# A change to a kernel

A Trainium2 kernel in Tile for eight cores. Each change is traced through the code before it is run; then its result is given, and at the end why.

## The inputs

From the reference program:

~~~python
D_MODEL = 2048
BATCH = 1
SEQ = 512
DEPTH = 1
HEAD_DIM = 128
CONV_WIDTH = D_MODEL // 2
CONV_GROUPS = CONV_WIDTH // HEAD_DIM
DIL_PAIRS = ((128, 1), (512, 4), (2048, 16))
N_DIL = len(DIL_PAIRS)
HEADS_PER_DIL = (D_MODEL // 2) // HEAD_DIM
N_PAT_HEADS = N_DIL * HEADS_PER_DIL
ATTN_OUT_WIDTH = HEADS_PER_DIL * HEAD_DIM
MIX_WIDTH = CONV_WIDTH + ATTN_OUT_WIDTH
QKV_WIDTH = N_PAT_HEADS * HEAD_DIM
PROJ_WIDTH = 3 * CONV_WIDTH + 3 * QKV_WIDTH
SPLITS = [CONV_WIDTH, 2 * CONV_WIDTH, 3 * CONV_WIDTH,
          3 * CONV_WIDTH + QKV_WIDTH, 3 * CONV_WIDTH + 2 * QKV_WIDTH]
D_FF = 256 * (-(-(8 * D_MODEL) // (3 * 256)))
N_BUCKETS = 32
MAX_DISTANCE = 2048
BLK = 128
LN_EPS = 1e-5
ALPHA = (2 * DEPTH) ** 0.25
BETA = (8 * DEPTH) ** -0.25
kernel_name = "hybrid_conv_dilated_attn_deepnorm_layer"
_drawn_inputs = setup_float32
def setup_float32(seed: int = 0) -> dict:
    key = jax.random.key(0)
    ks = jax.random.split(key, 13)
    f32 = jnp.float32
    col_scale = jnp.concatenate([
        jnp.full((CONV_WIDTH,), BETA, f32),
        jnp.ones((2 * CONV_WIDTH + 2 * QKV_WIDTH,), f32),
        jnp.full((QKV_WIDTH,), BETA, f32)])
    return {
        "x": jax.random.normal(ks[0], (BATCH, SEQ, D_MODEL), f32),
        "w_in": jax.random.normal(ks[1], (DEPTH, D_MODEL, PROJ_WIDTH), f32) * (D_MODEL ** -0.5) * col_scale,
        "conv_mix_w": jax.random.normal(ks[2], (DEPTH, 3, CONV_WIDTH), f32) * (3 ** -0.5),
        "w_out": jax.random.normal(ks[3], (DEPTH, MIX_WIDTH, D_MODEL), f32) * (MIX_WIDTH ** -0.5) * BETA,
        "ln1_g": 1.0 + 0.02 * jax.random.normal(ks[4], (DEPTH, D_MODEL), f32),
        "ln1_b": 0.02 * jax.random.normal(ks[5], (DEPTH, D_MODEL), f32),
        "w_up": jax.random.normal(ks[6], (DEPTH, D_MODEL, 2 * D_FF), f32) * (D_MODEL ** -0.5) * BETA,
        "ffn_conv_w": jax.random.normal(ks[7], (DEPTH, 3, 2 * D_FF), f32) * (3 ** -0.5),
        "ffn_conv_b": 0.02 * jax.random.normal(ks[8], (DEPTH, 2 * D_FF), f32),
        "w_down": jax.random.normal(ks[9], (DEPTH, D_FF, D_MODEL), f32) * (D_FF ** -0.5) * BETA,
        "ln2_g": 1.0 + 0.02 * jax.random.normal(ks[10], (DEPTH, D_MODEL), f32),
        "ln2_b": 0.02 * jax.random.normal(ks[11], (DEPTH, D_MODEL), f32),
        "rel_bias": 0.2 * jax.random.normal(ks[12], (N_BUCKETS, N_PAT_HEADS), f32),
    }
def setup_float32(seed=0):
    import zlib
    import numpy as np
    out = dict(_drawn_inputs(seed))
    spreads = {}
    factors = {'ln1_g': 7.775,
     'ln1_b': 7.433,
     'ffn_conv_b': 8.0,
     'ln2_g': 8.202,
     'ln2_b': 8.328,
     'rel_bias': 8.0}
    for name, (base, spread) in spreads.items():
        noise = np.random.default_rng([zlib.crc32(name.encode()), seed]).standard_normal(out[name].shape)
        drawn = base * np.exp(spread * noise) if base else spread * noise
        out[name] = __import__('jax').numpy.asarray(drawn.astype(out[name].dtype))
    for name, factor in factors.items():
        out[name] = (out[name] * factor).astype(out[name].dtype)
    return out
def setup_inputs():
    return {k: jnp.asarray(v).astype(jnp.bfloat16) for k, v in setup_float32(0).items()}
~~~

## The kernel

This version passes the check below.

~~~python
import math
import ml_dtypes
import numpy as np
import concourse.bass as bass
from concourse import mybir
from concourse.masks import make_identity
ALL = [list(range(8))]
BF = mybir.dt.bfloat16
F32 = mybir.dt.float32
ALU = mybir.AluOpType
ACT = mybir.ActivationFunctionType
AX = mybir.AxisListType
D = 2048
S = 512
HALF = 256
HD = 128
DILS = (1, 4, 16)
DFF = 5632
FC = DFF // 8
KT = D // 128
ALPHA = 2.0 ** 0.25
SCALE = HD ** -0.5
EPS = 1e-5
NEG = -1e30
def input_shard_spec():
    return {}
def _bucket(dist):
    n = np.maximum(dist, 1).astype(np.float32)
    large = 16 + (np.log(n / 16) / math.log(2048 / 16) * 16).astype(np.int32)
    large = np.minimum(large, 31)
    return np.where(dist < 16, dist, large).astype(np.int32)
def _bias_runs():
    runs = []
    for g, dil in enumerate(DILS):
        steps = np.arange(min(128, 511 // dil) + 1)
        b = _bucket(steps * dil)
        exact = -(-16 // dil)
        runs.append((g, 0, exact, slice(511 - (exact - 1) * dil, 512, dil)))
        for v in sorted(set(b[exact:])):
            ss = steps[exact:][b[exact:] == v]
            runs.append((g, int(v), 0, slice(511 - int(ss[-1]) * dil, 511 - int(ss[0]) * dil + 1, dil)))
    return runs
def kernel(tc, ins, outs):
    nc = tc.nc
    out = outs[0]
    x, w_in, w_up = ins["x"], ins["w_in"], ins["w_up"]
    pid = nc.sync.partition_id()
    gpid = nc.gpsimd.partition_id()
    ET = mybir.EngineType
    SYNC = mybir.DependencyInfo(mybir.DependencyClass.Sync, mybir.DependencyReason.DATA)
    def after(later, earlier):
        tc.add_manual_dep(later.ins, earlier.ins.name, SYNC, reason="paces the weight loads")
    bf16 = ml_dtypes.bfloat16
    p = np.arange(128)
    blk = ((p[:, None] // 8) == (p[None, :] // 8)).astype(np.float32) / D
    blk_d = nc.inline_tensor(blk, name="blk_c")
    pick_d = nc.inline_tensor((np.arange(135) == 8 * (p[:, None] % 16) + 7).astype(bf16), name="pick_c")
    scr = nc.dram_tensor("bias_scr", [3, 640], BF)
    O_WIN, O_XT, O_WUP, O_HT, O_R1, O_WOUT = 0, 49152, 65536, 110592, 126976, 143360
    O_STRIP = O_WOUT + 8192
    O_QK = O_STRIP + 3072
    O_V = O_QK + 6144
    O_CV = O_V + 3072
    O_Y = O_CV + 5152
    O_S = O_Y + 2048
    O_PART = O_S + 5120 + 2 * 2560 + 2560
    O_MISC = O_PART + 2 * 4096
    O_FF = O_QK + 1024
    O_UB = O_WOUT
    MAIN = O_MISC
    with (
        tc.sbuf_pool(name="main", bufs=1) as mp,
        tc.sbuf_pool(name="small", bufs=1) as sp,
        tc.psum_pool(name="ps", bufs=1) as pp,
        tc.manual_schedule(engines={ET.PE, ET.DVE, ET.Activation, ET.Pool, ET.SP}),
    ):
        def T(shape, dt, off, name):
            return mp.tile(shape, dt, name=name, offset=off)
        def psum(tag, shape=(128, 512), dt=F32):
            n = {"mm": 3, "s": 2, "pt": 1, "y": 1, "misc": 1}[tag]
            return pp.tile(list(shape), dt, tag=tag, bufs=n, name="ps_" + tag)
        loads = []
        def paced(dma, gate=None, us=2.9):
            ahead = 0.0
            for d, cost in reversed(loads):
                if ahead >= 2.5:
                    after(dma, d)
                    break
                ahead += cost
            if gate is not None:
                after(dma, gate)
            loads.append((dma, us))
        def wload(tile, base, k0=0, n=KT):
            return nc.sync.dma_start(
                tile[:, k0:k0 + n, :],
                w_in[0, k0 * 128:(k0 + n) * 128, bass.ds(pid * 128 + base, 128)].rearrange(
                    "(k p) c -> p k c", p=128
                ),
            )
        xs = [T([128, D], BF, O_WUP + 4096 * t, f"xs{t}") for t in range(4)]
        wq = [T([128, KT, 128], BF, O_WIN + 4096 * i, f"wq{i}") for i in range(6)]
        wv = T([128, 3, KT, 128], BF, O_WIN + 4096 * 6, "wv")
        wc = [T([128, KT, 128], BF, O_WIN + 4096 * (9 + i), f"wc{i}") for i in range(3)]
        ident = sp.tile([128, 128], BF, name="ident")
        make_identity(nc, ident[:])
        tbl = sp.tile([1, 3, 32], BF, name="tbl")
        with nc.allow_non_contiguous_dma(reason="96 table entries"):
            for g in range(3):
                nc.gpsimd.dma_start(
                    tbl[:, g, :], ins["rel_bias"][:, bass.ds(gpid + g * 8, 1)].rearrange("b o -> o b")
                )
        for t in range(3):
            nc.sync.dma_start(xs[t][:], x[0, t * 128:(t + 1) * 128, :])
        for k0 in range(0, KT, 4):
            loads.append((wload(wq[0], 3072, k0, 4), 0.73))
            if k0 < 8:
                half = slice(256 * k0, 256 * k0 + 1024)
                nc.sync.dma_start(xs[3][:, half], x[0, 384:512, half])
        for k0 in (0, 8):
            paced(wload(wq[1], 6144, k0, 8), us=1.46)
        for g in (1, 2):
            paced(wload(wq[2 * g][:], 3072 + g * 1024))
            paced(wload(wq[2 * g + 1][:], 6144 + g * 1024))
        for g in range(3):
            paced(wload(wv[:, g, :, :], 9216 + g * 1024))
        wv_last = loads[-1][0]
        for i in range(3):
            paced(wload(wc[i][:], 1024 * (0, 2, 1)[i]))
        blk_s = sp.tile([128, 128], F32, name="blk")
        GB = sp.tile([128, 4, 256], BF, name="GB")
        cwm = sp.tile([3, 128], BF, name="cwm")
        cwr = sp.tile([44, 128], BF, name="cwr")
        def col(tap, i):
            return 40 + tap if i == 5 else (5 * tap + i if i < 5 else 20 + 5 * tap + i - 6)
        def param_loads():
            nc.gpsimd.dma_start(cwm[:], ins["conv_mix_w"][0, :, bass.ds(gpid * 128, 128)])
            fw, fb = ins["ffn_conv_w"], ins["ffn_conv_b"]
            for part in range(2):
                base = part * DFF
                for t in range(3):
                    nc.gpsimd.dma_start(
                        cwr[20 * part + 5 * t:20 * part + 5 * t + 5, :],
                        fw[0, t, bass.ds(gpid * FC + base, 640)].rearrange("(i c) -> i c", c=128),
                    )
                nc.gpsimd.dma_start(
                    cwr[20 * part + 15:20 * part + 20, :],
                    fb[0, bass.ds(gpid * FC + base, 640)].rearrange("(i c) -> i c", c=128),
                )
                nc.gpsimd.dma_start(
                    cwr[40:43, 64 * part:64 * part + 64], fw[0, :, bass.ds(gpid * FC + base + 640, 64)]
                )
                nc.gpsimd.dma_start(
                    cwr[43:44, 64 * part:64 * part + 64], fb[0:1, bass.ds(gpid * FC + base + 640, 64)]
                )
            nc.gpsimd.dma_start(blk_s[:], blk_d[:, :])
            for i, n in enumerate(("ln1_g", "ln1_b", "ln2_g", "ln2_b")):
                gb = nc.gpsimd.dma_start(
                    GB[:, i, :], ins[n][0, :].rearrange("(c f) -> c f", c=8).unsqueeze(0).to_broadcast([16, 8, 256])
                )
                after(gb, wv_last)
        wout = T([128, 2, D], BF, O_WOUT, "wout")
        for i in range(2):
            paced(nc.sync.dma_start(wout[:, i, :], ins["w_out"][0, bass.ds(pid * 128 + 1024 * i, 128), :]), us=1.5)
        xres = [sp.tile([128, 256], BF, name=f"xres{t}") for t in range(4)]
        for t in range(4):
            paced(nc.sync.dma_start(
                xres[t][:], x[0, bass.ds(pid * 16 + t * 128, 16), :].rearrange("p (c f) -> (p c) f", c=8)
            ), us=0.2)
        xT = T([128, KT, S], BF, O_XT, "xT")
        qk = [T([128, S], BF, O_QK + 1024 * i, f"qk{i}") for i in range(6)]
        def xpose(t, *groups):
            for k0, n, tag, eng in groups:
                pt = psum(tag, (128, n, 128), BF)
                for j in range(n):
                    k = k0 + j
                    nc.tensor.transpose(pt[:, j, :], xs[t][:, k * 128:(k + 1) * 128], ident[:])
                eng(xT[:, k0:k0 + n, t * 128:(t + 1) * 128], pt[:])
        def reversed_tiles(tile, lo, hi):
            return tile[:, lo:hi].rearrange("d (t q) -> d t q", q=128)[:, :, ::-1]
        def evict_qk(i, ps):
            if i % 2 == 0:
                nc.scalar.mul(reversed_tiles(qk[i], 0, 512), ps[:].rearrange("d (t q) -> d t q", q=128), SCALE)
            else:
                nc.vector.tensor_copy(qk[i][:], ps[:])
        def proj_qk(i):
            ps = psum("mm")
            for k in range(KT):
                nc.tensor.matmul(ps[:], wq[i][:, k, :], xT[:, k, :], start=k == 0, stop=k == KT - 1)
            evict_qk(i, ps)
        warm = T([128, 256], BF, O_S + 7168, "warm")
        nc.vector.memset(warm[:], 0.0)
        def keep_warm(n):
            ps = psum("y", (128, 256))
            for _ in range(n):
                nc.tensor.matmul(ps[:], warm[:, 0:128], warm[:], start=True, stop=True)
        keep_warm(14)
        dve, act = nc.vector.tensor_copy, nc.scalar.copy
        xpose(0, (0, 8, "s", dve), (8, 5, "pt", act), (13, 3, "s", dve))
        xpose(1, (0, 8, "s", dve), (8, 5, "misc", act), (13, 3, "s", dve))
        xpose(2, (0, 4, "s", dve), (4, 5, "pt", act), (9, 7, "s", dve))
        ps_a, ps_b = psum("mm", (128, 384)), psum("mm", (128, 128))
        def first_q(ps, sl, k0):
            for k in range(k0, k0 + 4):
                nc.tensor.matmul(ps[:], wq[0][:, k, :], xT[:, k, sl], start=k == 0, stop=k == KT - 1)
        first_q(ps_a, slice(0, 384), 0)
        xpose(3, (0, 8, "s", dve))
        first_q(ps_a, slice(0, 384), 4)
        xpose(3, (8, 5, "misc", act), (13, 3, "s", dve))
        for k0 in (0, 4):
            first_q(ps_b, slice(384, 512), k0)
        for k0 in (8, 12):
            first_q(ps_a, slice(0, 384), k0)
            first_q(ps_b, slice(384, 512), k0)
        for ps, lo, hi in ((ps_a, 0, 384), (ps_b, 384, 512)):
            nc.scalar.mul(reversed_tiles(qk[0], lo, hi), ps[:].rearrange("d (t q) -> d t q", q=128), SCALE)
        bvec = T([1, 3, 640], BF, O_PART + 3840, "bvec")
        nc.vector.memset(bvec[:], NEG)
        for g, b, exact, sl in _bias_runs():
            if exact:
                dil = DILS[g]
                nc.vector.tensor_copy(bvec[:, g, sl], tbl[:, g, 0:(exact - 1) * dil + 1:dil][:, ::-1])
            else:
                n = (sl.stop - 1 - sl.start) // sl.step + 1
                nc.vector.tensor_copy(bvec[:, g, sl], tbl[:, g, b:b + 1].to_broadcast([1, n]))
        nc.gpsimd.dma_start(scr[:, :].unsqueeze(0), bvec[:])
        strips = T([128, 3, 512], BF, O_STRIP, "strips")
        nc.gpsimd.dma_start(strips[:], bass.AP(scr, 0, [[1, 128], [640, 3], [1, 512]]))
        param_loads()
        mhalf = sp.tile([128, 2], F32, name="mhalf")
        nc.gpsimd.memset(mhalf[:], -0.5)
        z_eps = [sp.tile([128, 257], F32, name=f"z_eps{i}") for i in range(2)]
        for z_ in z_eps:
            nc.gpsimd.memset(z_[:, 256:257], math.sqrt(256 * EPS))
        one_ = sp.tile([128, 1], F32, name="one_")
        proj_qk(1)
        proj_qk(2)
        proj_qk(3)
        proj_qk(4)
        proj_qk(5)
        cw = sp.tile([128, 47], F32, name="cw")
        def params():
            ps = psum("mm", (128, 48), BF)
            nc.tensor.transpose(ps[:, 0:44], cwr[:], ident[0:44, 0:44])
            nc.tensor.transpose(ps[:, 44:47], cwm[:], ident[0:3, 0:3])
            nc.vector.tensor_copy(cw[:], ps[:, 0:47])
        V = T([128, 4, 384], BF, O_V, "V")
        u_sb = T([128, S], BF, O_CV, "u_sb")
        tcv = T([128, S + 8], F32, O_CV + 1024, "tcv")
        ccv = T([128, S], F32, O_CV + 1024 + 2080, "ccv")
        yT = [T([128, S], BF, O_Y + 1024 * i, f"yT{i}") for i in range(2)]
        nc.vector.memset(tcv[:, 0:2], 0.0)
        def v_tile(t, g0=0, g1=3):
            n = 128 * (g1 - g0)
            ps = psum("mm", (128, n))
            for k in range(KT):
                nc.tensor.matmul(
                    ps[:], xT[:, k, t * 128:(t + 1) * 128], wv[:, g0:g1, k, :], start=k == 0, stop=k == KT - 1
                )
            nc.scalar.copy(V[:, t, 128 * g0:128 * g1], ps[:])
        def conv(i, h):
            lo, hi = h * HALF, (h + 1) * HALF
            ps = psum("mm")
            for k in range(KT):
                nc.tensor.matmul(ps[:, 0:HALF], wc[i][:, k, :], xT[:, k, lo:hi], start=k == 0, stop=k == KT - 1)
            if i == 0:
                nc.scalar.copy(u_sb[:, lo:hi], ps[:, 0:HALF])
            elif i == 1:
                nc.vector.tensor_tensor(tcv[:, 2 + lo:2 + hi], u_sb[:, lo:hi], ps[:, 0:HALF], ALU.mult)
                c_ = ccv[:, lo:hi]
                nc.scalar.activation(c_, tcv[:, lo:hi], ACT.Identity, scale=cw[:, 44:45])
                for tap in (1, 2):
                    nc.vector.scalar_tensor_tensor(
                        c_, tcv[:, lo + tap:hi + tap], cw[:, 44 + tap:45 + tap], c_, ALU.mult, ALU.add
                    )
            else:
                nc.vector.tensor_tensor(yT[0][:, lo:hi], ccv[:, lo:hi], ps[:, 0:HALF], ALU.mult)
        att = {}
        def scores(n):
            spans, off = [], 0
            for g in range(3):
                k0 = max(0, n - 1) if g == 0 else 0
                spans.append((g, k0, off))
                off += 128 * (n + 1 - k0)
            W = off
            s_sb = T([128, 1280], F32, O_WUP + 34816 + 5120 * (n % 2), f"s_sb{n}")
            for g, k0, o in spans:
                w = 128 * (n + 1 - k0)
                ps = psum((("pt", "misc", "mm" if n == 1 else "y") if n % 2 else ("s", "s", "y"))[g])
                nc.tensor.matmul(
                    ps[:, 0:w], qk[2 * g][:, n * 128:(n + 1) * 128], qk[2 * g + 1][:, k0 * 128:(n + 1) * 128],
                    start=True, stop=True,
                )
                nc.vector.tensor_tensor(s_sb[:, o:o + w], ps[:, 0:w], strips[:, g, 512 - w:512], ALU.add)
            att[n] = (s_sb, W, spans)
        def scores_max(n):
            s_sb, W, spans = att[n]
            st = sp.tile([128, 4], F32, tag="attst", bufs=2, name="attst")
            nc.vector.reduce_max(st[:, 0:1], s_sb[:, 0:W], axis=AX.X, negate=True)
            P = T([128, W], BF, O_S + (0, 768, 2304, 4352)[n], f"P{n}")
            att[n] = (P, [(g, k0 + j, o + 128 * j) for g, k0, o in spans for j in range(n + 1 - k0)], st, s_sb)
            if n < 3:
                exponent(n)
        def exponent(n):
            P, _, st, s_sb = att[n]
            nc.scalar.activation(P[:], s_sb[:, 0:P.shape[1]], ACT.Exp, bias=st[:, 0:1], accum_out=st[:, 1:2])
        def scaleP(n):
            P, blocks, st, _ = att[n]
            nc.vector.reciprocal(st[:, 2:3], st[:, 1:2])
            nc.vector.tensor_scalar(P[:], P[:], st[:, 2:3], None, ALU.mult)
        def probsT(n):
            P, blocks, _, _ = att[n]
            PT = T([128, 1280], BF, O_S + 6912 + 2560 * (n % 2), f"PT{n}")
            half = (len(blocks) + 1) // 2
            for b0, nb, tag in ((0, half, "pt"), (half, len(blocks) - half, "misc")):
                pt = psum(tag, (128, 1024), BF)
                for j in range(nb):
                    o = blocks[b0 + j][2]
                    nc.tensor.transpose(pt[:, j * 128:(j + 1) * 128], P[:, o:o + 128], ident[:])
                eng = nc.vector.tensor_copy if b0 == 0 else nc.scalar.copy
                eng(PT[:, b0 * 128:(b0 + nb) * 128], pt[:, 0:nb * 128])
            att[n] = (PT, blocks)
        def values(n):
            PT, blocks = att[n]
            py = psum("y", (128, 128))
            for i, (g, kb, o) in enumerate(blocks):
                nc.tensor.matmul(
                    py[:], V[:, kb, g * 128:(g + 1) * 128], PT[:, i * 128:(i + 1) * 128],
                    start=i == 0, stop=i == len(blocks) - 1,
                )
            nc.scalar.copy(reversed_tiles(yT[1], n * 128, (n + 1) * 128), py[:].unsqueeze(1))
        npart = [0]
        evicted = [None]
        def short_k(t, tags):
            pss = {}
            for c in range(4):
                pss[c] = psum(tags[c])
                lhs, rhs = down(c)[0]
                nc.tensor.matmul(pss[c][:], lhs[:, t * 128:(t + 1) * 128], rhs, start=True, stop=False)
            return pss
        def send_tile(cc, sem, recv, ops, t, late=False, fine=False, tags=None, on_act=False, begun=None):
            part = T([128, 8, 256], BF, O_PART + 4096 * (npart[0] % 2), f"part{npart[0]}")
            npart[0] += 1
            inc = 0
            pss = {} if begun is None else begun
            nk = len(ops(0))
            def mms(c, lo, hi):
                for j in range(lo, hi):
                    lhs, rhs = ops(c)[j]
                    nc.tensor.matmul(
                        pss[c][:], lhs[:, t * 128:(t + 1) * 128], rhs, start=j == 0, stop=j == nk - 1
                    )
            def evict(c):
                nonlocal inc
                dst = part[:, 2 * c:2 * c + 2, :].rearrange("p a b -> p (a b)")
                evicted[0] = (nc.scalar.copy if on_act or c % 2 == 0 else nc.vector.tensor_copy)(dst, pss[c][:])
                if fine:
                    for e in (2 * c, 2 * c + 1):
                        inc += cc.remote_dma_broadcast_einops(
                            recv[e:128:8, :, :], part[:, e, :], remote_sem=sem, rearrange="R (S p) f -> S p R f"
                        )
            done = [len(pss) // 4] * 4
            def upto(c, hi):
                if c not in pss:
                    pss[c] = psum(tags[c])
                mms(c, done[c], hi)
                done[c] = hi
            if late:
                for c in range(2):
                    upto(c, nk - 1)
                upto(2, done[2] + 1)
            for c in range(4):
                upto(c, nk)
                evict(c)
            if not fine:
                inc = cc.remote_dma_broadcast_einops(
                    recv[:], part[:], remote_sem=sem, rearrange="R (S p) c f -> S (p c) R f"
                )
            cc.wait_inc(sem, inc, acquire=[recv[:]])
        def send_last(cc, sems, recv, ops, t, hooks):
            part = T([128, 8, 256], BF, O_PART + 4096 * (npart[0] % 2), f"part{npart[0]}")
            npart[0] += 1
            waits = []
            tok = slice(t * 128, (t + 1) * 128)
            for es, tags in (((0, 2, 1, 3), ("y", "misc", "pt", "s")), ((4, 6, 5, 7), ("mm", "mm", "mm", "s"))):
                pss = {}
                def mms(e, lo, hi):
                    for j in range(lo, hi):
                        if (e, j) in hooks:
                            hooks[e, j]()
                        lhs, rhs = ops(e // 2)[j]
                        nc.tensor.matmul(
                            pss[e][:], lhs[:, tok], rhs[:, 256 * (e % 2):256 * (e % 2) + 256], start=j == 0, stop=j == 5
                        )
                for e, tag in zip(es, tags):
                    pss[e] = psum(tag, (128, 256))
                    mms(e, 0, 1)
                for e in es:
                    mms(e, 1, 6)
                    nc.scalar.copy(part[:, e, :], pss[e][:])
                    inc = cc.remote_dma_broadcast_einops(
                        recv[:, e, :], part[:, e, :], remote_sem=sems[e], rearrange="R (S p) f -> S (R p) f"
                    )
                    waits.append((e, inc))
            return waits
        def wait_pieces(cc, sems, recv, waits):
            for e, inc in waits:
                cc.wait_inc(sems[e], inc, acquire=[recv[:, e, :]])
        ln = {}
        stats = {}
        def norm_a(key, n, j, recv, resid):
            if j == 0:
                stats[key] = sp.tile([128, 5, n], F32, tag=f"lnst{n}", bufs=2, name="lnst")
            st = stats[key]
            z = sp.tile([128, 256], F32, tag="z", bufs=2, name="z")
            zz = sp.tile([128, 256], F32, tag="zz", bufs=2, name="zz")
            nc.vector.tensor_reduce(zz[:], recv[:].rearrange("p r f -> p f r"), AX.X, ALU.add)
            nc.vector.scalar_tensor_tensor(
                z[:], resid[:], ALPHA, zz[:], ALU.mult, ALU.add, accum_out=st[:, 0, j:j + 1]
            )
            zq = sp.tile([128, 257], F32, tag="zq", bufs=2, name="zq")
            nc.scalar.activation(zq[:, 0:256], z[:], ACT.Square, accum_out=st[:, 1, j:j + 1])
            ln[key, j] = z
        def norm_stats(st, pm, n):
            for j in range(n):
                nc.vector.tensor_scalar(st[:, 3, j:j + 1], pm[:, 0, j:j + 1], pm[:, 0, j:j + 1], None, ALU.mult)
            nc.vector.scalar_tensor_tensor(st[:, 4, :], pm[:, 1, :], EPS, st[:, 3, :], ALU.add, ALU.subtract)
            nc.vector.tensor_copy(st[:, 2, :], pm[:, 0, :])
            nc.gpsimd.tensor_tensor(st[:, 4, :], st[:, 4, :], mhalf[:, 0:n], ALU.pow)
        def norm_apply(st, zs, gi, outs_):
            zz = [sp.tile([128, 256], F32, tag="zz", bufs=2, name="zz") for _ in zs]
            for j, z in enumerate(zs):
                nc.vector.scalar_tensor_tensor(
                    zz[j][:], z[:], st[:, 2, j:j + 1], GB[:, gi, :], ALU.subtract, ALU.mult
                )
            for j in range(len(zs)):
                nc.vector.scalar_tensor_tensor(
                    outs_[j][:], zz[j][:], st[:, 4, j:j + 1], GB[:, gi + 1, :], ALU.mult, ALU.add
                )
        def norm_b(key, n, gi, outs_, tag="misc"):
            st = stats[key]
            pm = psum(tag, (128, 2, n))
            nc.tensor.matmul(pm[:], blk_s[:], st[:, 0:2, :], start=True, stop=True)
            norm_stats(st, pm, n)
            norm_apply(st, [ln[key, j] for j in range(n)], gi, outs_)
        def sum_last(recv):
            ps = psum("y", (128, 256))
            for i, e in enumerate(last_order):
                nc.tensor.matmul(ps[:], pick[:, 7 - e:135 - e], recv[:, e, :], start=i == 0, stop=i == 7)
            return ps
        def sum_dve(recv):
            zz = sp.tile([128, 256], F32, tag="zz", bufs=2, name="zz")
            nc.vector.tensor_reduce(zz[:], recv[:].rearrange("p r f -> p f r"), AX.X, ALU.add)
            return zz
        def quick_norm(total, z_eps, resid, gi, out_, split, tag="misc"):
            st, m2, sd, mean_ = (
                sp.tile([128, w], F32, tag=f"quick{i}", bufs=2, name=f"quick{i}") for i, w in enumerate((2, 1, 1, 1))
            )
            zq = sp.tile([128, 257], F32, tag="zq", bufs=2, name="zq")
            zz = sp.tile([128, 256], F32, tag="zz", bufs=2, name="zz")
            z = z_eps[:, 0:256]
            def sums():
                nc.vector.scalar_tensor_tensor(
                    z, resid[:], ALPHA, total[:], ALU.mult, ALU.add, accum_out=st[:, 0:1]
                )
                nc.vector.scalar_tensor_tensor(
                    zq[:], z_eps[:], 1.0, z_eps[:], ALU.mult, ALU.mult, accum_out=st[:, 1:2]
                )
            def rest():
                if split:
                    mean, sq = psum("misc", (128, 1)), psum("pt", (128, 1))
                    nc.tensor.matmul(mean[:], blk_s[:], st[:, 0:1], start=True, stop=True)
                    nc.tensor.matmul(sq[:], blk_s[:], st[:, 1:2], start=True, stop=True)
                    mean, sq = mean[:], sq[:]
                else:
                    pm = psum(tag, (128, 2))
                    nc.tensor.matmul(pm[:], blk_s[:], st[:], start=True, stop=True)
                    mean, sq = pm[:, 0:1], pm[:, 1:2]
                nc.vector.tensor_scalar(m2[:], mean, mean, -1.0, ALU.mult, ALU.mult)
                if not split:
                    nc.vector.tensor_copy(mean_[:], mean)
                    mean = mean_[:]
                nc.scalar.activation(sd[:], sq, ACT.Sqrt, bias=m2[:])
                nc.vector.scalar_tensor_tensor(zz[:], z, mean, GB[:, gi, :], ALU.subtract, ALU.mult)
                nc.vector.reciprocal(sd[:], sd[:])
                nc.vector.scalar_tensor_tensor(out_[:], zz[:], sd[:], GB[:, gi + 1, :], ALU.mult, ALU.add)
            return sums, rest
        h1 = [sp.tile([128, 256], BF, name=f"h1_{t}") for t in range(4)]
        hT = [T([128, 8, 512], BF, O_HT + 8192 * h, f"hT{h}") for h in range(2)]
        recv1 = [T([128, 8, 256], BF, O_R1 + 4096 * t, f"recv1_{t}") for t in range(4)]
        def gather_h(cc, sem, h):
            hs = sp.tile([128, 2, 8, 2, 16], BF, tag="hs", bufs=2, name="hs")
            for t in range(2):
                hh = h1[2 * h + t]
                pt = psum(("misc", "pt")[t], (128, 2, 128), BF)
                for j in range(2):
                    nc.tensor.transpose(pt[:, j, :], hh[:, j * 128:(j + 1) * 128], ident[:])
                src = pt[:].rearrange("d j (p c) -> d j c p", c=8)
                for j in range(2):
                    if t == 0:
                        nc.vector.tensor_copy(hs[:, j, :, t, :], src[:, j])
                    else:
                        nc.scalar.copy(hs[:, j, :, t, :], src[:, j])
            inc = cc.remote_dma_broadcast_einops(
                hT[h][:], hs[:].rearrange("d j c t p -> d (j c t p)"), remote_sem=sem, repeat="R p f -> S p R f"
            )
            cc.wait_inc(sem, inc, acquire=[hT[h][:]])
        wup = [T([128, 4, 2 * FC], BF, O_WUP + 11264 * q, f"wup{q}") for q in range(4)]
        wdn = T([128, 5, D], BF, O_WIN, "wdn")
        wdn5 = T([128, 2, 512], BF, O_WIN + 20480, "wdn5")
        actT = T([128, 6, S], BF, O_WIN + 24576 + 32768, "actT")
        ub = T([128, 11, S + 2], BF, O_UB, "ub")
        nff = [0]
        def load_up(q, gate=None):
            rows_ = slice(q * 512, (q + 1) * 512)
            for (dst0, src0, n, us) in ((0, 0, 704, 2.1), (768, DFF, 640, 1.9), (704, DFF + 640, 64, 0.4)):
                paced(nc.sync.dma_start(
                    wup[q][:, :, dst0:dst0 + n],
                    w_up[0, rows_, bass.ds(pid * FC + src0, n)].rearrange("(k p) c -> p k c", p=128),
                ), gate, us)
        def load_down(gate):
            for i in range(5):
                paced(nc.sync.dma_start(wdn[:, i, :], ins["w_down"][0, bass.ds(pid * FC + i * 128, 128), :]), gate, 1.5)
            for u in range(2):
                src = ins["w_down"][0, bass.ds(pid * FC + 640, 64), :].rearrange("r (m u f) -> u r m f", u=2, f=512)
                paced(nc.sync.dma_start(wdn5[64 * u:64 * u + 64], src[u]), gate, 0.4)
        def up_conv(i, h):
            lo, hi = h * HALF, (h + 1) * HALF
            ps = psum(("mm", "s", "mm", "s", "mm", "y")[nff[0] % 6])
            po = ps[:, 0:HALF].rearrange("c (t r p) -> c t r p", t=2, r=8)
            hv = hT[h][:].rearrange("d r (j c t p) -> d j c t r p", j=2, c=8, t=2)
            for kt in range(KT):
                nc.tensor.matmul(
                    po, wup[kt // 4][:, kt % 4, i * 128:(i + 1) * 128], hv[:, kt % 2, kt // 2], start=kt == 0, stop=kt == KT - 1
                )
            nc.scalar.copy(ub[:, i, 2 + lo:2 + hi], ps[:, 0:HALF])
            cv = T([128, HALF], F32, O_FF + 1024 * (nff[0] % 6), f"cv{nff[0]}")
            nff[0] += 1
            nc.scalar.activation(
                cv[:], ps[:, 0:HALF], ACT.Identity, bias=cw[:, col(3, i):col(3, i) + 1],
                scale=cw[:, col(2, i):col(2, i) + 1],
            )
            for tap in (1, 0):
                nc.vector.scalar_tensor_tensor(
                    cv[:], ub[:, i, tap + lo:tap + hi], cw[:, col(tap, i):col(tap, i) + 1], cv[:], ALU.mult, ALU.add
                )
            return cv
        pend = []
        def gate_flush():
            while pend:
                i, h, ca, cg = pend.pop()
                lo, hi = h * HALF, (h + 1) * HALF
                sg = sp.tile([128, HALF], BF, tag="sg", bufs=2, name="sg")
                if cg is None:
                    nc.scalar.activation(sg[0:64, :], ca[64:128, :], ACT.Silu)
                    nc.vector.tensor_tensor(actT[0:64, 5, lo:hi], ca[0:64, :], sg[0:64, :], ALU.mult)
                    nc.vector.tensor_copy(actT[64:128, 5, lo:hi], actT[0:64, 5, lo:hi])
                else:
                    nc.scalar.activation(sg[:], cg[:], ACT.Silu)
                    nc.vector.tensor_tensor(actT[:, i, lo:hi], ca[:], sg[:], ALU.mult)
        def up_pair(i, h):
            ca = up_conv(i, h)
            gate_flush()
            cg = None if i == 5 else up_conv(6 + i, h)
            pend.append((i, h, ca, cg))
        def store(t, fin, p0=0, np_=16):
            for_out = out[0, t * 128:(t + 1) * 128, :].rearrange("(r p) (c f) -> p c r f", r=8, c=8)
            (nc.sync if t < 3 or p0 % 8 == 0 else nc.scalar).dma_start(
                for_out[p0:p0 + np_].rearrange("p c r f -> (p c) r f"), fin[8 * p0:8 * p0 + 8 * np_]
            )
        pick = T([128, 135], BF, O_R1, "pick")
        last_order = (0, 2, 1, 3, 4, 6, 5, 7)
        def mix(c):
            return [(yT[k], wout[:, k, c * 512:(c + 1) * 512]) for k in (1, 0)]
        def down(c):
            u = slice(64 * (c % 2), 64 * (c % 2) + 64)
            return [(actT[u, 5, :], wdn5[u, c // 2, :])] + [
                (actT[:, k, :], wdn[:, k, c * 512:(c + 1) * 512]) for k in range(5)
            ]
        v_tile(0, 0, 2)
        scores(0)
        scores_max(0)
        scores(1)
        scores_max(1)
        v_tile(1, 0, 2)
        scaleP(0)
        v_tile(0, 2, 3)
        v_tile(1, 2, 3)
        scores(2)
        scaleP(1)
        probsT(0)
        scores_max(2)
        conv(0, 0)
        probsT(1)
        params()
        conv(1, 0)
        values(0)
        conv(2, 0)
        values(1)
        scaleP(2)
        one, two, three = ("mm", "mm", "s", "s"), ("mm", "mm", "mm", "s"), ("mm", "mm", "mm", "mm")
        with tc.collective(
            replica_groups=ALL, shared_outs=[r[:] for r in recv1] + [h[:] for h in hT], sems=6
        ) as cc:
            load_up(0)
            load_up(1)
            send_tile(cc, cc.sems[0], recv1[0], mix, 0, late=True, tags=one)
            scores(3)
            scores_max(3)
            send_tile(cc, cc.sems[1], recv1[1], mix, 1, tags=three, on_act=True)
            for q in (2, 3):
                load_up(q, evicted[0])
            exponent(3)
            scaleP(3)
            v_tile(2)
            probsT(2)
            v_tile(3)
            norm_a("mA", 2, 0, recv1[0], xres[0])
            conv(0, 1)
            norm_a("mA", 2, 1, recv1[1], xres[1])
            values(2)
            probsT(3)
            norm_b("mA", 2, 0, h1[0:2], "s")
            conv(1, 1)
            values(3)
            gather_h(cc, cc.sems[4], 0)
            conv(2, 1)
            send_tile(cc, cc.sems[2], recv1[2], mix, 2, late=True, tags=one)
            send_tile(cc, cc.sems[3], recv1[3], mix, 3, tags=three)
            load_down(cc.last_trigger)
            nc.vector.memset(ub[:, :, 0:2], 0.0)
            up_pair(5, 0)
            norm_a("mB", 2, 0, recv1[2], xres[2])
            norm_a("mB", 2, 1, recv1[3], xres[3])
            up_pair(0, 0)
            up_pair(1, 0)
            norm_b("mB", 2, 0, h1[2:4])
            up_pair(2, 0)
            up_pair(3, 0)
            nc.sync.dma_start(pick[:], pick_d[:, :])
            gather_h(cc, cc.sems[5], 1)
            up_pair(4, 0)
            gate_flush()
        recv3 = [T([128, 8, 256], BF, O_WIN + 24576 + 4096 * t, f"recv3_{t}") for t in range(4)]
        fin = [T([128, 8, 256], BF, O_WIN + 40960 + 4096 * t, f"fin{t}") for t in range(4)]
        h2 = [T([128, 256], BF, O_XT + 14336 + 512 * t, f"h2_{t}") for t in range(4)]
        def spread(cc, t, nparts=1):
            n = 128 // nparts
            return [
                (q, cc.remote_dma_broadcast_einops(
                    fin[t][n * q:n * q + n], h2[t][n * q:n * q + n, :],
                    remote_sem=cc.sems[fin_sem[t] + q], repeat="R p f -> S p R f",
                )) for q in range(nparts)
            ]
        def finish(cc, t, waits, nparts=1):
            n = 128 // nparts
            for q, inc in waits:
                cc.wait_inc(cc.sems[fin_sem[t] + q], inc, acquire=[fin[t][n * q:n * q + n]])
                store(t, fin[t], q * n // 8, n // 8)
        fin_sem = (12, 13, 14, 18)
        with tc.collective(
            replica_groups=ALL, shared_outs=[r[:] for r in recv3] + [f[:] for f in fin], sems=22
        ) as cc:
            begun = short_k(0, ("mm", "y", "s", "mm")), short_k(1, ("misc", "pt", "s", "mm"))
            send_tile(cc, cc.sems[0], recv3[0], down, 0, late=True, begun=begun[0])
            send_tile(cc, cc.sems[1], recv3[1], down, 1, begun=begun[1])
            up_pair(5, 1)
            norm_a("fA", 2, 0, recv3[0], h1[0])
            norm_a("fA", 2, 1, recv3[1], h1[1])
            up_pair(0, 1)
            up_pair(1, 1)
            up_pair(2, 1)
            norm_b("fA", 2, 2, h2[0:2])
            up_pair(3, 1)
            for t in range(2):
                finish(cc, t, spread(cc, t))
            up_pair(4, 1)
            gate_flush()
            nc.scalar.activation(one_[:], z_eps[0][:, 256:257], ACT.Sqrt)
            send_tile(cc, cc.sems[2], recv3[2], down, 2, late=True, fine=True, begun=short_k(2, two))
            norm2 = []
            def start_norm2():
                norm2.extend(quick_norm(sum_dve(recv3[2]), z_eps[0], h1[2], 2, h2[2], False))
                norm2[0]()
            hooks = {(6, 1): start_norm2, (5, 5): lambda: norm2[1]()}
            pieces = cc.sems[3:11]
            landing = send_last(cc, pieces, recv3[3], down, 3, hooks)
            wait_pieces(cc, pieces, recv3[3], landing[:-1])
            parts2 = spread(cc, 2, 4)
            wait_pieces(cc, pieces, recv3[3], landing[-1:])
            finish(cc, 2, parts2[:3], 4)
            for step in quick_norm(sum_last(recv3[3]), z_eps[1], h1[3], 2, h2[3], True):
                step()
            parts3 = spread(cc, 3, 4)
            finish(cc, 2, parts2[3:], 4)
            finish(cc, 3, parts3, 4)
~~~

## The check

Each version is built for the chip and then run in the instruction-level simulator with its race detector on. The run must end, and the outputs must be finite and agree with the reference within bounds. A version can fail by a data race, a semaphore race, a deadlock, NaN or inf, wrong values, a read of memory that it has not written, or a refusal by the build. The simulator fills memory that was never written with NaN and refuses most reads of bytes that still belong to an earlier tile. Tile gives a tile its slot at its first write; tiles of one tag take their slots in the order in which the code first writes them, while other ready work may be reordered; a deadlock over slots is found when the kernel is built.

## Change 1, to the kernel above

~~~diff
--- before.py
+++ after.py
@@ -447,11 +447,21 @@
             for i, e in enumerate(last_order):
                 nc.tensor.matmul(ps[:], pick[:, 7 - e:135 - e], recv[:, e, :], start=i == 0, stop=i == 7)
             return ps
-        def sum_dve(recv):
+        def sum_some(recv, n):
             zz = sp.tile([128, 256], F32, tag="zz", bufs=2, name="zz")
-            nc.vector.tensor_reduce(zz[:], recv[:].rearrange("p r f -> p f r"), AX.X, ALU.add)
+            nc.vector.tensor_reduce(zz[:], recv[:, 0:n, :].rearrange("p r f -> p f r"), AX.X, ALU.add)
             return zz
-        def quick_norm(total, z_eps, resid, gi, out_, split, tag="misc"):
+        def sum_rest(recv, resid, n):
+            w = resid
+            for r in range(n, 8):
+                w_ = sp.tile([128, 256], F32, tag="z", bufs=2, name="z")
+                if r == n:
+                    nc.gpsimd.scalar_tensor_tensor(w_[:], w[:], ALPHA, recv[:, r, :], ALU.mult, ALU.add)
+                else:
+                    nc.gpsimd.tensor_tensor(w_[:], w[:], recv[:, r, :], ALU.add)
+                w = w_
+            return w
+        def quick_norm(total, z_eps, resid, scale, gi, out_, split, tag="misc"):
             st, m2, sd, mean_ = (
                 sp.tile([128, w], F32, tag=f"quick{i}", bufs=2, name=f"quick{i}") for i, w in enumerate((2, 1, 1, 1))
             )
@@ -460,7 +470,7 @@
             z = z_eps[:, 0:256]
             def sums():
                 nc.vector.scalar_tensor_tensor(
-                    z, resid[:], ALPHA, total[:], ALU.mult, ALU.add, accum_out=st[:, 0:1]
+                    z, resid[:], scale, total[:], ALU.mult, ALU.add, accum_out=st[:, 0:1]
                 )
                 nc.vector.scalar_tensor_tensor(
                     zq[:], z_eps[:], 1.0, z_eps[:], ALU.mult, ALU.mult, accum_out=st[:, 1:2]
@@ -678,8 +688,9 @@
             nc.scalar.activation(one_[:], z_eps[0][:, 256:257], ACT.Sqrt)
             send_tile(cc, cc.sems[2], recv3[2], down, 2, late=True, fine=True, begun=short_k(2, two))
             norm2 = []
+            rest2 = sum_rest(recv3[2], h1[2], 6)
             def start_norm2():
-                norm2.extend(quick_norm(sum_dve(recv3[2]), z_eps[0], h1[2], 2, h2[2], False))
+                norm2.extend(quick_norm(sum_some(recv3[2], 6), z_eps[0], rest2, 1.0, 2, h2[2], False))
                 norm2[0]()
             hooks = {(6, 1): start_norm2, (5, 5): lambda: norm2[1]()}
             pieces = cc.sems[3:11]
@@ -688,7 +699,7 @@
             parts2 = spread(cc, 2, 4)
             wait_pieces(cc, pieces, recv3[3], landing[-1:])
             finish(cc, 2, parts2[:3], 4)
-            for step in quick_norm(sum_last(recv3[3]), z_eps[1], h1[3], 2, h2[3], True):
+            for step in quick_norm(sum_last(recv3[3]), z_eps[1], h1[3], ALPHA, 2, h2[3], True):
                 step()
             parts3 = spread(cc, 3, 4)
             finish(cc, 2, parts2[3:], 4)
~~~

### Trace

1. The diff, hunk by hunk.
 - `sum_dve` becomes `sum_some(recv, n)`: same `zz` tag (2 slots), reduces only `recv[:, 0:n, :]`.
 - New `sum_rest(recv, resid, n)`: Pool instructions, tiles of tag `z` (2 slots, [128, 256] F32), reads `recv[:, r, :]` for r from n to 7.
 - `quick_norm` gains a parameter `scale` before `gi`; `sums` uses it in place of `ALPHA`.
 - Tail: `rest2 = sum_rest(recv3[2], h1[2], 6)` is traced after tile 2's `send_tile` and before `send_last`; `start_norm2` passes `rest2, 1.0`.
 - Last call: `ALPHA` is passed explicitly.
 No PSUM bank, semaphore or fixed offset changes.

2. Arguments. The signature is `(total, z_eps, resid, scale, gi, out_, split, tag)`. The tile 2 call gives total=`sum_some(recv3[2], 6)`, z_eps[0], resid=`rest2`, scale=1.0, gi=2, out_=`h2[2]`, split=False. The tile 3 call gives resid=`h1[3]`, scale=`ALPHA`, gi=2, `h2[3]`, True. No other call of `quick_norm` or `sum_dve` is printed, so no stale argument shift remains.

3. Arithmetic. Is every source counted once? `sum_some` takes r = 0..5. `sum_rest` with n=6 runs two trips. Trip r=6 writes `ALPHA * h1[2] + recv[:, 6, :]`; trip r=7 takes that as `w` and adds `recv[:, 7, :]`. `sums` then forms `rest2 * 1.0 + total`, which is ALPHA·h1 plus all eight parts. Before, it was `h1 * ALPHA + total` over eight. ALPHA is applied once. Partials are F32 both ways, so only the rounding order moves. The accumulator output still sums the complete z into `st[:, 0:1]`, and the second pass still squares all 257 columns of `z_eps[0]`.

4. Shapes and views. `recv3[2]` is [128, 8, 256]; `recv[:, 0:6, :]` rearranged gives [128, 256, 6], reduced over X to [128, 256], matching `zz`. `recv[:, 6, :]` is [128, 256], step 1, as are `h1[2]` and the `z` tile. The fine send writes `recv[e:128:8, :, :]` from all eight sources, and e runs 0..7, so each partition has its eight rows before the wait.

5. When may Pool read `recv3[2]`? `send_tile` ends in `cc.wait_inc(sem, inc, acquire=[recv[:]])`, traced before `rest2`. The acquire names the whole tile, so an access of it traced later depends on that wait through the tile's access history, whichever engine issues it. The printed code already uses different engines after such acquires: DVE for `norm_a`, PE for `sum_last`, SP in `store`. `h1[2]` was written on DVE in the first collective by `norm_b("mB", ...)`. A race on either input is closed by these dependencies.

6. Slots of tag `z`. Writes in code order: two each from the mA, mB and fA calls of `norm_a`, then r=6, then r=7. The two fA tiles are last read by `norm_apply` inside `norm_b("fA", 2, 2, h2[0:2])`, traced well earlier. So r=6 takes the first fA slot and r=7 the second, each after a DVE read that does not depend on these Pool instructions. `rest2` lives in the second slot until `sums` on DVE, and no later `z` tile is requested. Both trips can be live together: two tiles, two slots. No slot cycle appears.

7. Tag `zz`. `sum_some` takes one slot inside the hook, and `quick_norm`'s own `zz` is the next. Tile 3's `quick_norm` takes one more, after `sums` has read the first. The counts are those of `sum_dve`.

8. Could the new Pool waits close a cycle across cores? The Pool additions wait for `recv3[2]`, whose sends are all traced before them on every core. If the remote triggers of `send_last` share Pool's queue, they are merely delayed until tile 2 lands; tile 2's landing needs nothing from `send_last`. DVE's `start_norm2` waits for Pool's r=7. PE's hook at (5, 5) waits for those sums through `norm2[1]()`. At (6, 1), `start_norm2` issues only DVE work. Pieces 0, 2, 1, 3, 4 and 6 have been traced for sending before (5, 5), and none feeds `recv3[2]`. The graph goes one way: tile 2 arrival, Pool, DVE, PE.

9. Neighbours on Pool. r=7 reads r=6's output on the same partitions. The Trainium skill's GPSIMD page warns that consecutive Pool instructions are no barrier between Q7 cores; here core k reads only its own 16 partitions, with the same start partition 0, and Tile orders the pair through the `z` tile anyway. DVE running beside these can block on the shared SBUF port, which costs time and does not alter values.

10. Legality. All operands of both Pool instructions are SBUF (`mp` and `sp` pools), so the PSUM ban does not touch them. `tensor_tensor` on Pool already appears with `ALU.pow`; here it is add with F32 and bf16 inputs and an F32 output. Those are not all one integer type, so the ordinary fp32 elementwise path applies. Is `scalar_tensor_tensor` available on Pool? The Trainium skill does not say, neither listing nor forbidding it; it names only a start-partition check for that form, and here all starts are partition 0. The scalar is an immediate, so no pointer dtype question arises. F32 outputs leave no low-precision accumulation to object to. This remains the one point that the lines cannot settle.

11. Memory contents. `rest2` is fully written, 256 columns by 128 partitions, before `sums`. `z_eps[0][:, 256:257]` keeps its earlier memset. `recv3[2]` occupies O_WIN + 32768 for 4096 bytes, and no later tile is placed there, so the Pool reads cannot meet a reused range.

12. Weighing. The sum is complete, the slots free themselves in order, and the arrival wait covers the new reader. The riskiest new access is Pool's read of `recv3[2]`, closed by `cc.wait_inc(sem, inc, acquire=[recv[:]])` before it. The residual doubt is a build refusal of the scalar-tensor form on Pool, which no printed line supports. The forecast is that the version will pass.

Verdict before the run: it passes the check (chance of passing: 74 in 100).

### Result

The version was refused by the build.

~~~text
ValueError: I-1728: Engine Pool is invalid for TensorScalarPtr instruction. Must be DVE. A scalar_tensor_tensor runs only on the Vector engine (DVE), and the compiler refuses the program. Use nc.vector.scalar_tensor_tensor
~~~

## Trying a fix

The message says that engine Pool is invalid for TensorScalarPtr, the instruction behind `scalar_tensor_tensor`, which only DVE runs. The change adds one such call on Pool: `nc.gpsimd.scalar_tensor_tensor(w_[:], w[:], ALPHA, recv[:, r, :], ALU.mult, ALU.add)`, reached at r = 6 for `recv3[2]`. Step 10 left this form's legality open and leaned the wrong way. Every other `scalar_tensor_tensor` is on `nc.vector`. A repair must supply `ALPHA * h1[2]` once, without that form on Pool, and still add sources 6 and 7 there. Moving the whole call to `nc.vector` would be legal, but would give source 6 back to DVE. Scaling the residual with `nc.scalar.mul`, a call already used with `SCALE`, leaves both adds on Pool as plain `tensor_tensor`.

~~~diff
--- before.py
+++ after.py
@@ -453,11 +453,9 @@
             return zz
         def sum_rest(recv, resid, n):
-            w = resid
+            w = sp.tile([128, 256], F32, tag="z", bufs=2, name="z")
+            nc.scalar.mul(w[:], resid[:], ALPHA)
             for r in range(n, 8):
                 w_ = sp.tile([128, 256], F32, tag="z", bufs=2, name="z")
-                if r == n:
-                    nc.gpsimd.scalar_tensor_tensor(w_[:], w[:], ALPHA, recv[:, r, :], ALU.mult, ALU.add)
-                else:
-                    nc.gpsimd.tensor_tensor(w_[:], w[:], recv[:, r, :], ALU.add)
+                nc.gpsimd.tensor_tensor(w_[:], w[:], recv[:, r, :], ALU.add)
                 w = w_
             return w
~~~

Pool now gets only `tensor_tensor`, already accepted there with `ALU.pow`, and `scale` 1.0 stays right because ALPHA enters once through ScalarE. Tag `z` now has three writes on two slots: the r = 7 tile reuses the scaled residual's slot after r = 6 has read it, which is no cycle. The scaling waits for no arrival. The remaining doubt is the mixed F32 and bf16 inputs of the Pool adds, or a fault that the refusal hid. Chance of passing: 88 in 100.

The patched version passed the check.

The run confirms that the build accepts both Pool adds with F32 and bf16 inputs and that the scaled sum agrees; the patched version was not run on a chip. The patch cures the fault and gives up only the ALPHA scaling on Pool. "The scaling waits for no arrival" is too broad: it does not wait for `recv3[2]`, but `h1[2]` and the `z` slot rest on earlier arrivals. "Tag `z` now has three writes" counts only the tail; six precede them.

## Why change 1 failed

The build decides by instruction form and engine: `scalar_tensor_tensor` may be issued only on the Vector engine, whatever its operands, slots and waits. The rule comes from the build's message. Before the change the lines were protected because tile 2's ALPHA multiply was made in `sums` of `quick_norm` by `nc.vector.scalar_tensor_tensor`, and the sum over sources by `nc.vector.tensor_reduce`.

On a chip. The build refuses this version, so no program exists and nothing reaches a chip.

The trace in hindsight. Step 10 asked the deciding question, "Is `scalar_tensor_tensor` available on Pool?", and left it open; the forecast then took the lack of an objection as permission. The printed code gave a strong hint: all existing calls of that form, in `conv`, `norm_a`, `norm_stats`, `norm_apply`, `quick_norm` and `up_conv`, are on `nc.vector`, while the compute calls printed on `nc.gpsimd` are `memset` and one `tensor_tensor`. The precedent that the step cited covered only the r=7 instruction. Step 12 named the read of `recv3[2]` as the riskiest access instead of this instruction.

Step 8's statement that the Pool additions wait for `recv3[2]` holds: `cc.wait_inc` only declares the count, and the later readers wait. Step 11 is loose: it checked only later tiles for the range of `recv3[2]`, and that range is itself reused, since `wv` held those bytes before. The patched version passed with the same Pool reads of that tile.

To carry over. When a change moves arithmetic to Pool, check each instruction form for that engine separately: `scalar_tensor_tensor` is refused there and must run on DVE, while the `tensor_tensor` adds here, on SBUF operands that start at partition 0, with F32 and bf16 inputs and an F32 output, are accepted.
